# Hybrid layer: gated recurrence, pooling branch, and gated feed-forward, in fp32

A Trainium2 kernel in Tile, and a series of changes to it. Each change is traced through the code, then its result is given.

The kernel normalises 512 tokens and 16 meta tokens, transposes them into `nTh` and `nTl`, and multiplies them by weight blocks that are split into high and low F32R parts, with three matmuls per product. For each of four head groups, `hgrn` builds a score tile `scT` from blocks of size h = 1 to 64 and carries a state `S` between chunks, while `weave` interleaves the projections of other branches. The branches are merged, projected, normalised again and sent through the feed-forward part before the final norm is stored. Working tiles come from tagged pools (`g4` with 22 slots, `t5` with 8, `psh` with 3 PSUM banks, `psm` with 5). Tile derives all semaphores from the tile accesses and reuses a slot only when every access of its earlier tile is done.

## The inputs

The reference program's inputs, by name, type and shape:

~~~text
x: float32 [1, 512, 1024]
meta_tokens: float32 [16, 1024]
norm_mix_g: float32 [1, 1024]
w_in: float32 [1, 1024, 6656]
lb_raw: float32 [2, 1024]
hgrn_norm_g: float32 [1, 128]
pool_w: float32 [1, 4, 128, 128]
pool_scale: float32 [1, 512]
w_branch_a: float32 [1, 1024, 1024]
w_branch_b: float32 [1, 512, 1024]
w_out: float32 [1, 1024, 1024]
norm_ffn_g: float32 [1, 1024]
w_ffn_gate: float32 [1, 1024, 2816]
w_ffn_up: float32 [1, 1024, 2816]
w_ffn_down: float32 [1, 2816, 1024]
norm_final_g: float32 [1024]
~~~

## The kernel

This version passes the check below.

~~~python
from contextlib import ExitStack
import concourse.bass as bass
import concourse.tile as tile
from concourse import mybir
from concourse.masks import make_identity
from concourse._compat import with_exitstack
F32 = mybir.dt.float32
F32R = mybir.dt.float32r
I32 = mybir.dt.int32
AF = mybir.ActivationFunctionType
ALU = mybir.AluOpType
AX = mybir.AxisListType
P = 128
D = 1024
T = 512
NM = 16
TT = T + NM
KT = D // P
NH = 8
NG = 4
NC = T // P
POOL = 512
DFF = 2816
NF = DFF // P
EPS = 1e-6
O_Q, O_F, O_I, O_OG, O_P, O_GA, O_GB = 0, 1024, 2048, 3072, 4096, 4608, 5632
def f32(ap):
    return ap.bitcast(F32)
@with_exitstack
def hybrid_layer(ctx: ExitStack, tc: tile.TileContext, x, meta_tokens, norm_mix_g, w_in, lb_raw,
                 hgrn_norm_g, pool_w, pool_scale, w_branch_a, w_branch_b, w_out, norm_ffn_g,
                 w_ffn_gate, w_ffn_up, w_ffn_down, norm_final_g, out):
    nc = tc.nc
    cst = ctx.enter_context(tc.tile_pool(name="cst", bufs=1))
    wp = ctx.enter_context(tc.tile_pool(name="wp", bufs=3))
    big = ctx.enter_context(tc.tile_pool(name="big", bufs=1))
    g4 = ctx.enter_context(tc.tile_pool(name="g4", bufs=22))
    sm = ctx.enter_context(tc.tile_pool(name="sm", bufs=2))
    psm = ctx.enter_context(tc.tile_pool(name="psm", bufs=5, space=bass.MemoryType.PSUM))
    psh = ctx.enter_context(tc.tile_pool(name="psh", bufs=3, space=bass.MemoryType.PSUM))
    w_in = w_in[0]
    w_branch_a, w_branch_b, w_out = w_branch_a[0], w_branch_b[0], w_out[0]
    w_ffn_gate, w_ffn_up, w_ffn_down = w_ffn_gate[0], w_ffn_up[0], w_ffn_down[0]
    def g4t(name, dt=F32, shape=(P, 1024)):
        return g4.tile(list(shape), dt, tag="g4", name=name)
    def t5(name, cols=T):
        return sm.tile([P, TT], F32, tag="t5", name=name, bufs=8)[:, 0:cols]
    def bank(pool, name):
        return pool.tile([P, 512], F32, tag=pool.name, name=name)
    xt = []
    for c in range(NC):
        t = g4t(f"x{c}")
        xt.append(t)
    xm = g4t("xm")
    gmb = g4t("gmb")
    prow = cst.tile([32, P], F32, name="prow")
    pw = cst.tile([P, 4, P], F32, name="pw")
    def load_x(c):
        nc.sync.dma_start(xt[c], x[0, c * P:(c + 1) * P, :])
    ident = cst.tile([P, P], F32, name="ident")
    make_identity(nc, ident)
    mhalf = cst.tile([P, 4], F32, name="mhalf")
    nc.gpsimd.memset(mhalf, -0.5)
    mask = cst.tile([P, 5, 16], F32, name="mask")
    ones = cst.tile([P, 32], F32, name="ones")
    nc.vector.memset(ones, 1.0)
    maski = mask.bitcast(I32)
    def make_masks():
        for m, (h, step, hi) in enumerate(((1, 2, 0), (1, 2, 1), (2, 4, 1), (4, 8, 3), (8, 16, 7))):
            wide = sm.tile([P, 4, 16], F32, tag="mw", name=f"mw{m}", bufs=1)
            nc.gpsimd.memset(wide, 1.0)
            v = wide.rearrange("p c (b h) -> p c b h", h=h)
            for op_lo in (True, False):
                nc.gpsimd.affine_select(out=v, in_=v, compare_op=ALU.is_ge, fill=0.0, base=0 if op_lo else hi,
                                        pattern=[[-32, 4], [-step, 16 // h], [0, h]] if op_lo else
                                        [[32, 4], [step, 16 // h], [0, h]],
                                        channel_multiplier=1 if op_lo else -1)
            nc.vector.reduce_sum(mask[:, m, :], wide.rearrange("p c b -> p b c"), axis=AX.X)
    class Weights:
        def __init__(self):
            self.src, self.raw, self.parts, self.used = [], [], [], 0
        def add(self, src, kt, cols):
            self.src.append((src, kt, cols))
        def load(self, n):
            while len(self.raw) < min(n, len(self.src)):
                i = len(self.raw)
                src, kt, cols = self.src[i]
                raw = wp.tile([P, kt, cols], F32, tag="wr", name=f"wr{i}")
                nc.sync.dma_start(raw, src.rearrange("(k p) c -> p k c", p=P))
                self.raw.append(raw)
        def split(self, n):
            n = min(n, len(self.src))
            self.load(n)
            while len(self.parts) < n:
                self.high()
                self.low()
        def high(self):
            i = len(self.parts)
            _, kt, cols = self.src[i]
            h = wp.tile([P, kt, cols], F32R, tag="wh", name=f"wh{i}")
            nc.scalar.copy(out=h, in_=self.raw[i])
            self.parts.append([h])
        def low(self, eng=nc.vector):
            i = len(self.parts) - 1
            _, kt, cols = self.src[i]
            l = wp.tile([P, kt, cols], F32R, tag="wl", name=f"wl{i}")
            eng.tensor_sub(l, self.raw[i], f32(self.parts[i][0]))
            self.parts[i].append(l)
        def get(self, ahead=1):
            i = self.used
            self.used += 1
            self.split(i + 1 + ahead)
            self.load(i + 3 + ahead)
            return self.parts[i]
    W = Weights()
    def add_rows(w, rows, c0, cols, kn):
        for r in range(0, rows, kn * P):
            W.add(w[r:r + kn * P, c0:c0 + cols], kn, cols)
    def mm3(ps, sh, sl, mh, ml, first=True, last=True):
        nc.tensor.matmul(ps, sh, mh, start=first, stop=False)
        nc.tensor.matmul(ps, sh, ml, start=False, stop=False)
        nc.tensor.matmul(ps, sl, mh, start=False, stop=last)
    def rstd_of(ss, n, dim, name, rows=P):
        r = sm.tile([P, 4], F32, tag="rstd", name=name, bufs=6)
        nc.gpsimd.tensor_scalar(out=r[:rows, :n], in0=ss[:rows], scalar1=1.0 / dim, scalar2=EPS,
                                op0=ALU.mult, op1=ALU.add)
        nc.gpsimd.tensor_tensor(out=r[:rows, :n], in0=r[:rows, :n], in1=mhalf[:rows, :n], op=ALU.pow)
        return r
    def add_branch_b(j):
        add_rows(w_in, D, O_GB + j * 256, 256, 4)
        add_rows(w_branch_b, POOL, j * 256, 256, 4)
    def add_group(g):
        for o in (O_F, O_I, O_Q):
            add_rows(w_in, D, o + g * 256, 256, 4)
    add_group(0)
    for j in range(2):
        add_rows(w_in, D, O_P + j * 256, 256, 4)
    add_group(1)
    add_branch_b(0)
    add_branch_b(1)
    add_group(2)
    add_branch_b(2)
    add_group(3)
    add_branch_b(3)
    for j in range(4):
        add_rows(w_in, D, O_OG + j * 256, 256, 4)
    for j in range(4):
        add_rows(w_in, D, O_GA + j * 256, 256, 4)
        add_rows(w_branch_a, D, j * 256, 256, 4)
    for half in range(2):
        add_rows(w_out, D, half * 512, 512, 2)
    for j in range(NF // 2):
        add_rows(w_ffn_gate, D, j * 256, 256, 4)
        add_rows(w_ffn_up, D, j * 256, 256, 4)
    for half in range(2):
        add_rows(w_ffn_down, DFF, half * 512, 512, 2)
    nTh = big.tile([P, KT, TT], F32R, tag="bigA", name="nTh")
    nTl = big.tile([P, KT, TT], F32R, tag="bigB", name="nTl")
    def squares(src, rows, name):
        sq = g4t(f"sq_{name}")
        ss = sm.tile([P, 1], F32, tag="ss", name=f"ss_{name}", bufs=4)
        nc.scalar.activation(sq[:rows], src[:rows], AF.Square, accum_out=ss[:rows])
        return rstd_of(ss, 1, D, f"r_{name}", rows)
    def scale_rows(src, r, rows, gb, name):
        n = g4t(f"n_{name}")
        for q in range(2):
            qs = slice(q * 512, (q + 1) * 512)
            nc.vector.scalar_tensor_tensor(out=n[:rows, qs], in0=src[:rows, qs], scalar=r[:rows, 0:1],
                                           in1=gb[:rows, qs], op0=ALU.mult, op1=ALU.mult)
        return n
    def norm_rows(src, rows, gb, name):
        return scale_rows(src, squares(src, rows, name), rows, gb, name)
    def transposes(n, rows, name, q, pool=psh):
        ps = bank(pool, f"tp_{name}{q}")
        for j in range(4):
            k = 4 * q + j
            nc.tensor.transpose(ps[:, j * P:j * P + rows], n[:rows, k * P:(k + 1) * P],
                                ident[:rows, :rows])
        return ps.rearrange("p (k t) -> p k t", t=P)[:, :, :rows]
    def high_part(v, rows, th, col, q):
        nc.scalar.copy(out=th[:, 4 * q:4 * q + 4, col:col + rows], in_=v)
    def low_part(v, rows, th, tl, col, q):
        nc.vector.tensor_sub(tl[:, 4 * q:4 * q + 4, col:col + rows], v,
                             f32(th[:, 4 * q:4 * q + 4, col:col + rows]))
    def to_feature_major(n, rows, th, tl, col, name):
        for q in range(2):
            v = transposes(n, rows, name, q)
            high_part(v, rows, th, col, q)
            low_part(v, rows, th, tl, col, q)
    load_x(0)
    nc.sync.dma_start(gmb, norm_mix_g[0].partition_broadcast(P))
    load_x(1)
    W.load(1)
    nc.sync.dma_start(prow[0:16], lb_raw.rearrange("l (h p) -> (l h) p", p=P))
    nc.sync.dma_start(prow[16:20], pool_scale.rearrange("l (h p) -> (l h) p", p=P))
    nc.sync.dma_start(prow[20:21], hgrn_norm_g)
    nc.sync.dma_start(prow[21:29], norm_mix_g.rearrange("l (h p) -> (l h) p", p=P))
    load_x(2)
    W.load(2)
    nc.sync.dma_start(xm[:NM], meta_tokens)
    load_x(3)
    W.load(3)
    nc.sync.dma_start(pw, pool_w[0].rearrange("g c d -> c g d"))
    par = cst.tile([P, 29], F32, name="par")
    lmx = cst.tile([P, 8], F32, name="lmx")
    le = cst.tile([P, 16], F32, name="le")
    lb = cst.tile([P, 8], F32, name="lb")
    oml = cst.tile([P, 8], F32, name="oml")
    pscale = par[:, 16:20]
    hgain = par[:, 20:21]
    def load_parameters():
        pps = bank(psm, "pps")
        nc.tensor.transpose(pps[:, 0:29], prow[0:29, :], ident[0:29, 0:29])
        nc.vector.tensor_copy(par, pps[:, 0:29])
    def parameters():
        nc.vector.tensor_tensor(lmx, par[:, 0:8], par[:, 8:16], ALU.max)
        nc.vector.tensor_sub(le[:, 0:8], par[:, 0:8], lmx)
        nc.vector.tensor_sub(le[:, 8:16], par[:, 8:16], lmx)
        nc.scalar.activation(le, le, AF.Exp)
        nc.vector.tensor_add(oml, le[:, 0:8], le[:, 8:16])
        nc.vector.reciprocal(oml, oml)
        nc.vector.tensor_mul(lb, le[:, 0:8], oml)
        nc.vector.tensor_scalar(out=oml, in0=lb, scalar1=-1.0, scalar2=1.0, op0=ALU.mult, op1=ALU.add)
    NT = lambda k: (nTh[:, k, :], nTl[:, k, :])
    def pair(hs, ls):
        def f(k):
            ts = slice((k % 2) * T, (k % 2 + 1) * T)
            return hs[k // 2][:, ts], ls[k // 2][:, ts]
        return f
    def product(name, mov, nk, done, cuts=((0, T),)):
        pss = [[bank(psm, f"pj_{name}{j}{i}")[:, 0:b - a] for i, (a, b) in enumerate(cuts)] for j in range(2)]
        for k0 in range(0, nk, 4):
            wh, wl = W.get()
            for j in range(2):
                js = slice(j * P, (j + 1) * P)
                for k in range(4):
                    mh, ml = mov(k0 + k)
                    for ps, (a, b) in zip(pss[j], cuts):
                        mm3(ps, wh[:, k, js], wl[:, k, js], mh[:, a:b], ml[:, a:b],
                            k0 + k == 0, k0 + k == nk - 1)
                    yield
                if k0 + 4 == nk:
                    done(j, pss[j])
    CUT = 256
    METAS = ((0, CUT), (CUT, TT))
    oT = [None] * NG
    grp = [None] * NG
    def load_group(g, first=False):
        F, kk, qq = g4t(f"F{g}"), g4t(f"k{g}"), g4t(f"q{g}")
        Fm = sm.tile([P, 2, NM], F32, tag="Fm", name=f"Fm{g}")
        km = sm.tile([P, 2, NM], F32, tag="km", name=f"km{g}")
        vt = big.tile([P, D], F32, tag=f"tok{g}", name=f"v{g}")
        vm = sm.tile([NM, 2 * P], F32, tag="vm", name=f"vm{g}")
        grp[g] = F, kk, qq, Fm, km, vt, vm
        def f_done(hh, ps):
            hd = 2 * g + hh
            p0, p1 = ps
            fv = F[:, hh * T:(hh + 1) * T]
            nc.scalar.activation(fv[:, 0:CUT], p0, AF.Sigmoid)
            nc.scalar.activation(fv[:, CUT:T], p1[:, 0:T - CUT], AF.Sigmoid)
            nc.scalar.activation(Fm[:, hh, :], p1[:, T - CUT:TT - CUT], AF.Sigmoid)
            for t, o in ((fv, kk[:, hh * T:(hh + 1) * T]), (Fm[:, hh, :], km[:, hh, :])):
                nc.vector.tensor_scalar(out=t, in0=t, scalar1=oml[:, hd:hd + 1],
                                        scalar2=lb[:, hd:hd + 1], op0=ALU.mult, op1=ALU.add)
                nc.vector.tensor_scalar(out=o, in0=t, scalar1=-1.0, scalar2=1.0,
                                        op0=ALU.mult, op1=ALU.add)
        if first:
            yield from first_product(f_done)
        else:
            yield from product(f"f{g}", NT, KT, f_done, METAS)
        vT = []
        def v_done(hh, ps):
            t = t5(f"vT{g}{hh}", TT)
            nc.scalar.copy(out=t[:, 0:CUT], in_=ps[0])
            nc.scalar.copy(out=t[:, CUT:TT], in_=ps[1])
            vT.append(t)
        yield from product(f"v{g}", NT, KT, v_done, METAS)
        def q_done(hh, ps):
            sg = t5(f"sgq{g}{hh}")
            nc.scalar.activation(sg, ps[0], AF.Sigmoid)
            nc.vector.tensor_mul(qq[:, hh * T:(hh + 1) * T], ps[0], sg)
        for i, _ in enumerate(product(f"q{g}", NT, KT, q_done)):
            yield
            if i in (4, 5):
                pt = bank(psh, f"pvt{g}{i}")
                for c2 in range(2):
                    for hh in range(2):
                        c = 2 * (i - 4) + c2
                        nc.tensor.transpose(pt[:, c2 * 256 + hh * P:c2 * 256 + (hh + 1) * P],
                                            vT[hh][:, c * P:(c + 1) * P], ident)
                nc.scalar.copy(out=vt[:, (i - 4) * 512:(i - 3) * 512], in_=pt)
            elif i == 6:
                pt = bank(psh, f"pvm{g}")
                for hh in range(2):
                    nc.tensor.transpose(pt[:NM, hh * P:(hh + 1) * P], vT[hh][:, T:TT], ident)
                nc.vector.tensor_copy(vm, pt[:NM, 0:2 * P])
    def first_product(done):
        pss = [[bank(psm, f"pj_f0{j}{i}")[:, 0:b - a] for i, (a, b) in enumerate(METAS)] for j in range(2)]
        order = {mybir.EngineType.PE, mybir.EngineType.Activation, mybir.EngineType.DVE, mybir.EngineType.Pool}
        mk = tc.manual_schedule(engines=order)
        mk.__enter__()
        warm = bank(psh, "warm")
        for i in range(30):
            nc.tensor.transpose(warm[:, 0:P], ident, ident)
        def hl(v, rows, col, q):
            high_part(v, rows, nTh, col, q)
            low_part(v, rows, nTh, nTl, col, q)
        def part(i, b, passes=range(3)):
            a, e = METAS[i]
            h, l = W.parts[b]
            for p in passes:
                for j in range(2):
                    js = slice(j * P, (j + 1) * P)
                    for k in range(4):
                        mh, ml = NT(4 * b + k)
                        nc.tensor.matmul(pss[j][i], (h, l, h)[p][:, k, js], (mh, mh, ml)[p][:, a:e],
                                         start=b == 0 and p == 0 and k == 0, stop=b == 1 and p == 2 and k == 3)
        r0 = squares(xt[0], P, "x0")
        r1 = squares(xt[1], P, "x1")
        n0 = scale_rows(xt[0], r0, P, gmb, "x0")
        v00 = transposes(n0, P, "x0", 0)
        v01 = transposes(n0, P, "x0", 1)
        high_part(v00, P, nTh, 0, 0)
        high_part(v01, P, nTh, 0, 1)
        n1 = scale_rows(xt[1], r1, P, gmb, "x1")
        low_part(v00, P, nTh, nTl, 0, 0)
        low_part(v01, P, nTh, nTl, 0, 1)
        W.high()
        W.low(nc.gpsimd)
        hl(transposes(n1, P, "x1", 0), P, P, 0)
        hl(transposes(n1, P, "x1", 1), P, P, 1)
        r2 = squares(xt[2], P, "x2")
        load_parameters()
        part(0, 0)
        W.high()
        W.low()
        n2_ = scale_rows(xt[2], r2, P, gmb, "x2")
        r3 = squares(xt[3], P, "x3")
        rm = squares(xm, NM, "m")
        part(0, 1, (0, 1))
        n3 = scale_rows(xt[3], r3, P, gmb, "x3")
        nm_ = g4t("n_m")
        nc.vector.tensor_scalar(out=nm_[:NM], in0=xm[:NM], scalar1=rm[:NM, 0:1], scalar2=None, op0=ALU.mult)
        v20 = transposes(n2_, P, "x2", 0)
        v21 = transposes(n2_, P, "x2", 1)
        high_part(v20, P, nTh, 2 * P, 0)
        high_part(v21, P, nTh, 2 * P, 1)
        part(0, 1, (2,))
        mt = g4t("mt")[:, 0:KT * NM].rearrange("p (k t) -> p k t", t=NM)
        tm = bank(psh, "tp_m").rearrange("p (k t) -> p k t", t=NM)[:, 0:KT, :]
        for k in range(KT):
            nc.tensor.transpose(tm[:, k, :], nm_[:NM, k * P:(k + 1) * P], ident[:NM, :NM])
        nc.vector.tensor_tensor(mt, tm, par[:, 21:29].unsqueeze(2).to_broadcast([P, KT, NM]), ALU.mult)
        nc.scalar.copy(out=nTh[:, :, T:TT], in_=mt)
        low_part(v20, P, nTh, nTl, 2 * P, 0)
        low_part(v21, P, nTh, nTl, 2 * P, 1)
        hl(transposes(n3, P, "x3", 0), P, 3 * P, 0)
        hl(transposes(n3, P, "x3", 1), P, 3 * P, 1)
        nc.vector.tensor_sub(nTl[:, :, T:TT], mt, f32(nTh[:, :, T:TT]))
        parameters()
        W.high()
        W.low()
        part(1, 0)
        part(1, 1)
        W.used = 2
        W.load(5)
        for j in range(2):
            done(j, pss[j])
        make_masks()
        mk.__exit__(None, None, None)
        yield
    def halves(ap, h):
        v = ap.rearrange("p (b two h) -> p b two h", two=2, h=h)
        return v[:, :, 0, :], v[:, :, 1, :]
    def totals(t, h, n, out):
        a, b = halves(t, 1)
        nc.vector.tensor_mul(out, a[:, :, 0], b[:, :, 0])
    def widen(t, h, k, q=None):
        a, b = halves(t, 1)
        if q is not None:
            q1 = halves(q, h)[1]
            nc.vector.tensor_tensor(q1, q1, a.to_broadcast(list(q1.shape)), ALU.mult)
        k0 = halves(k, h)[0]
        nc.vector.tensor_tensor(k0, k0, b.to_broadcast(list(k0.shape)), ALU.mult)
    def hgrn(g):
        F, kk, qq, Fm, km, vt, vm = grp[g]
        scT, Q, tt = g4t(f"scT{g}"), g4t(f"Q{g}"), g4t(f"tt{g}")
        tot = {1: F}
        off = 0
        for h in (2, 4, 8, 16, 32, 64, 128):
            tot[h] = tt[:, off:off + 1024 // h]
            off += 1024 // h
        nc.vector.tensor_mul(Q, qq, F)
        M2 = g4t(f"M2{g}").rearrange("p (w c) -> p w c", c=32)
        dS = t5(f"dS{g}", 256).rearrange("p (i c) -> p i c", c=32)
        E = t5(f"E{g}")
        qe, qo = halves(qq, 1)
        ke = halves(kk, 1)[0]
        nc.vector.tensor_mul(E, qe[:, :, 0], ke[:, :, 0])
        nc.scalar.copy(out=M2[:, :, 0:16], in_=qo[:, :, 0].rearrange("p (w b) -> p w b", b=16))
        totals(F, 1, 1024, tot[2])
        kmf = km.rearrange("p a m -> p (a m)")
        tm = Fm.rearrange("p a m -> p (a m)")
        for h in (1, 2, 4, 8):
            widen(tm, h, kmf)
            if h < 8:
                t2 = sm.tile([P, 16 // h], F32, tag="tm", name=f"tm{g}_{h}")
                totals(tm, h, 32 // h, t2)
                tm = t2
        yield
        sc4 = scT.rearrange("p (i c) -> p i c", c=P)
        nc.gpsimd.memset(scT, 0.0)
        wins = [(i, c) for i in range(8) for c in range(4)]
        def masked(m, h):
            return maski[:, m, :].rearrange("p (b h) -> p b h", h=h).unsqueeze(1).to_broadcast([P, 8, 16 // h, h])
        for h in (1, 2, 4, 8, 16, 32, 64):
            ps = bank(psh, f"psc{g}_{h}")
            if h == 1:
                for c in range(4):
                    nc.tensor.matmul(ps[32 * c:32 * c + 32, 0:P], ones, E.rearrange(
                        "p (i w b) -> p i w b", i=8, w=4)[:, :, c, :], start=True, stop=True)
            elif h <= 8:
                n = 32 if h == 2 else 16
                for i, c in wins:
                    o = (4 * i + c) * 32
                    mv = M2[:, 4 * i + c, :] if h == 2 else halves(Q[:, o:o + 32], h)[1]
                    nc.tensor.matmul(ps[32 * c:32 * c + 32, i * n:(i + 1) * n], kk[:, o:o + 32], mv,
                                     start=True, stop=True)
            else:
                for i in range(8):
                    for b in range(0, P, 2 * h):
                        o = i * P + b
                        nc.tensor.matmul(ps[b:b + h, i * h:(i + 1) * h], kk[:, o:o + h],
                                         Q[:, o + h:o + 2 * h], start=True, stop=True)
            if h == 4:
                pk = bank(psh, f"pkm{g}")
                for hh in range(2):
                    nc.tensor.transpose(pk[:NM, hh * P:(hh + 1) * P], km[:, hh, :], ident)
                kmT = sm.tile([NM, 2 * P], F32, tag="kmT", name=f"kmT{g}", bufs=1)
                nc.vector.tensor_copy(kmT, pk[:NM, 0:2 * P])
            if h == 16:
                pS = bank(psh, f"pS{g}")
                for hh in range(2):
                    hs = slice(hh * P, (hh + 1) * P)
                    nc.tensor.matmul(pS[:, hs], kmT[:, hs], vm[:, hs], start=True, stop=True)
                S = sm.tile([P, 2 * P], F32, tag="S", name=f"S{g}_0", bufs=5)
                nc.vector.tensor_copy(S, pS[:, 0:2 * P])
                Ss = [S]
            widen(tot[h], h, kk, Q)
            if h > 1:
                totals(tot[h], h, 1024 // h, tot[2 * h])
            if h == 1:
                nc.scalar.copy(out=M2[:, :, 16:32].rearrange("p w (b h) -> p w b h", h=2),
                               in_=halves(Q, 2)[1].rearrange("p (w b) h -> p w b h", b=8))
                nc.vector.tensor_tensor(dS[:, :, 0:32:2], ps[:, 0:P].rearrange("p (i b) -> p i b", i=8),
                                        mask[:, 0, :].unsqueeze(1).to_broadcast([P, 8, 16]), ALU.mult)
            elif h <= 8:
                v = ps[:, 0:256 if h == 2 else P].rearrange("p (i c) -> p i c", i=8)
                if h == 2:
                    nc.vector.tensor_tensor(dS[:, :, 1:32:2], v[:, :, 0:16],
                                            mask[:, 1, :].unsqueeze(1).to_broadcast([P, 8, 16]), ALU.mult)
                    v = v[:, :, 16:32]
                nc.vector.copy_predicated(
                    dS.rearrange("p i (b two h) -> p i b two h", two=2, h=h)[:, :, :, 1, :],
                    masked({2: 2, 4: 3, 8: 4}[h], h), v.rearrange("p i (b h) -> p i b h", h=h))
                if h == 8:
                    for c in range(4):
                        nc.scalar.copy(out=sc4[32 * c:32 * c + 32, :, 32 * c:32 * c + 32],
                                       in_=dS[32 * c:32 * c + 32])
            else:
                for b in range(0, P, 2 * h):
                    nc.scalar.copy(out=sc4[b:b + h, :, b + h:b + 2 * h],
                                   in_=ps[b:b + h, 0:8 * h].rearrange("p (i c) -> p i c", i=8))
            yield
        khT = g4t(f"khT{g}")
        pt = [bank(psh, f"pkt{g}_{i}") for i in range(2)]
        for c in range(3):
            for hh in range(2):
                nc.tensor.transpose(pt[c // 2][:, (c % 2) * 256 + hh * P:(c % 2) * 256 + (hh + 1) * P],
                                    kk[:, hh * T + c * P:hh * T + (c + 1) * P], ident)
        nc.scalar.copy(out=khT[:, 0:512], in_=pt[0])
        nc.scalar.copy(out=khT[:, 512:768], in_=pt[1][:, 0:256])
        yield
        pU = [bank(psh, f"pU{g}_{i}") for i in range(2)]
        for c in range(3):
            for hh in range(2):
                nc.tensor.matmul(pU[c // 2][:, (c % 2) * 256 + hh * P:(c % 2) * 256 + (hh + 1) * P],
                                 khT[:, c * 256 + hh * P:c * 256 + (hh + 1) * P],
                                 vt[:, c * 256 + hh * P:c * 256 + (hh + 1) * P], start=True, stop=True)
        for c in range(3):
            S2 = sm.tile([P, 2 * P], F32, tag="S", name=f"S{g}_{c + 1}", bufs=5)
            for hh in range(2):
                hs = slice(hh * P, (hh + 1) * P)
                e = hh * 4 + c
                nc.vector.scalar_tensor_tensor(
                    out=S2[:, hs], in0=Ss[c][:, hs], scalar=tot[128][:, e:e + 1],
                    in1=pU[c // 2][:, (c % 2) * 256 + hh * P:(c % 2) * 256 + (hh + 1) * P],
                    op0=ALU.mult, op1=ALU.add)
            Ss.append(S2)
        yield
        on = g4t(f"on{g}")
        for cp in range(2):
            po = bank(psh, f"po{g}_{cp}")
            for c2 in range(2):
                c = 2 * cp + c2
                for hh in range(2):
                    dst = po[:, c2 * 256 + hh * P:c2 * 256 + (hh + 1) * P]
                    ts = slice(hh * T + c * P, hh * T + (c + 1) * P)
                    nc.tensor.matmul(dst, Q[:, ts], Ss[c][:, hh * P:(hh + 1) * P], start=True, stop=False)
                    nc.tensor.matmul(dst, scT[:, ts], vt[:, c * 256 + hh * P:c * 256 + (hh + 1) * P],
                                     start=False, stop=True)
            sq = t5(f"osq{g}_{cp}")
            nc.scalar.activation(sq, po, AF.Square)
            ss = sm.tile([P, 4], F32, tag="oss", name=f"oss{g}_{cp}")
            nc.vector.reduce_sum(ss, sq.rearrange("p (i e) -> p i e", e=P), axis=AX.X)
            r = rstd_of(ss, 4, P, f"or{g}_{cp}")
            nc.vector.tensor_tensor(on[:, cp * 512:(cp + 1) * 512].rearrange("p (i e) -> p i e", e=P),
                                    po.rearrange("p (i e) -> p i e", e=P),
                                    r[:, 0:4].unsqueeze(2).to_broadcast([P, 4, P]), ALU.mult)
        yield
        og = g4t(f"oT{g}")
        for hh in range(2):
            pt = bank(psh, f"pot{g}_{hh}")
            for c in range(4):
                nc.tensor.transpose(pt[:, c * P:(c + 1) * P], on[:, c * 256 + hh * P:c * 256 + (hh + 1) * P], ident)
            nc.scalar.activation(og[:, hh * T:(hh + 1) * T], pt, AF.Copy, scale=hgain)
        oT[g] = og
    ybh, ybl, mB = [None] * 2, [None] * 2, [None] * 4
    pls = [None] * 4
    def pool_sums(i):
        def p_done(j, ps):
            g = 2 * i + j
            win = 2 << g
            p0, p1 = ps
            u = t5(f"u{g}", TT)
            nc.scalar.copy(out=u[:, NM:NM + CUT], in_=p0)
            nc.scalar.copy(out=u[:, NM + CUT:TT], in_=p1[:, 0:T - CUT])
            nc.scalar.copy(out=u[:, 0:NM], in_=p1[:, T - CUT:TT - CUT])
            s, lo = u, 0
            for e in range(g + 1):
                st = 1 << e
                lo2 = lo + st if e < g else NM
                s2 = t5(f"us{g}_{e}", TT)
                nc.vector.tensor_add(s2[:, lo2:TT], s[:, lo2:TT], s[:, lo2 - st:TT - st])
                s, lo = s2, lo2
            pl = t5(f"pl{g}")
            nc.vector.scalar_tensor_tensor(out=pl, in0=s[:, NM:TT], scalar=1.0 / win, in1=u[:, NM:TT],
                                           op0=ALU.mult, op1=ALU.subtract)
            pls[g] = pl
        yield from product(f"p{i}", NT, KT, p_done, METAS)
    def pool_mix(i):
        ybh[i], ybl[i] = g4t(f"ybh{i}", F32R), g4t(f"ybl{i}", F32R)
        for j in range(2):
            g = 2 * i + j
            py = bank(psm, f"py{g}")
            nc.tensor.matmul(py, pw[:, g, :], pls[g], start=True, stop=True)
            yh = ybh[i][:, j * T:(j + 1) * T]
            nc.scalar.activation(yh, py, AF.Copy, scale=pscale[:, g:g + 1])
            nc.vector.scalar_tensor_tensor(out=ybl[i][:, j * T:(j + 1) * T], in0=py,
                                           scalar=pscale[:, g:g + 1], in1=f32(yh),
                                           op0=ALU.mult, op1=ALU.subtract)
            yield
    def gates(name):
        sgs = []
        def done(i, ps):
            sg = t5(f"sg{name}{i}")
            nc.scalar.activation(sg, ps[0], AF.Sigmoid)
            sgs.append(sg)
        return sgs, done
    def branch_b(j):
        sgs, done = gates(f"b{j}")
        yield from product(f"gb{j}", NT, KT, done)
        mB[j] = g4t(f"mB{j}")
        yield from product(f"b{j}", pair(ybh, ybl), 4, lambda i, ps: nc.vector.tensor_mul(
            mB[j][:, i * T:(i + 1) * T], ps[0], sgs[i]))
    yah, yal = [None] * 4, [None] * 4
    def gate_a(j):
        yah[j], yal[j] = g4t(f"yah{j}", F32R), g4t(f"yal{j}", F32R)
        def done(i, ps):
            sg, ya = t5(f"sgo{j}{i}"), t5(f"ya{j}{i}")
            ts = slice(i * T, (i + 1) * T)
            nc.scalar.activation(sg, ps[0], AF.Sigmoid)
            nc.vector.tensor_mul(ya, ps[0], sg)
            nc.vector.tensor_mul(ya, ya, oT[j][:, ts])
            nc.scalar.copy(out=yah[j][:, ts], in_=ya)
            nc.vector.tensor_sub(yal[j][:, ts], ya, f32(yah[j][:, ts]))
        yield from product(f"og{j}", NT, KT, done)
    def chain(*gens):
        for s in gens:
            yield from s
    def run(gen):
        for _ in gen:
            pass
    def weave(a, b, n):
        for _ in a:
            for _ in range(n):
                next(b, None)
        run(b)
    run(load_group(0, True))
    weave(hgrn(0), chain(pool_sums(0), pool_sums(1), pool_mix(0), load_group(1)), 7)
    weave(hgrn(1), chain(pool_mix(1), branch_b(0), branch_b(1), load_group(2)), 9)
    weave(hgrn(2), chain(branch_b(2), load_group(3)), 6)
    weave(hgrn(3), chain(branch_b(3), gate_a(0), gate_a(1), gate_a(2)), 6)
    run(gate_a(3))
    mh, ml = [None] * 4, [None] * 4
    def merge(j):
        sgs, done = gates(f"a{j}")
        yield from product(f"ga{j}", NT, KT, done)
        mh[j], ml[j] = g4t(f"mh{j}", F32R), g4t(f"ml{j}", F32R)
        def a_done(i, ps):
            ts = slice(i * T, (i + 1) * T)
            m = t5(f"m{j}{i}")
            nc.vector.tensor_mul(m, ps[0], sgs[i])
            nc.vector.tensor_add(m, m, mB[j][:, ts])
            nc.scalar.copy(out=mh[j][:, ts], in_=m)
            nc.vector.tensor_sub(ml[j][:, ts], m, f32(mh[j][:, ts]))
        yield from product(f"a{j}", pair(yah, yal), KT, a_done)
    for j in range(4):
        run(merge(j))
    def token_major(nk, st, evac, name, together=3, cut=False):
        nb = nk // 2
        for half in range(2):
            halved = cut and half == 1
            ps = [bank(psm, f"p{name}{half}_{c}") for c in range(NC)]
            p2 = bank(psh, f"p{name}_h") if halved else None
            def part(c, b, w, ends=None):
                if ends is None and halved and c == NC - 1:
                    part(c, b, w, (0, 256))
                    part(c, b, w, (256, 512))
                    return
                a, e = ends or (0, 512)
                pt = (p2 if a > 0 else ps[c])[:, 0:e - a]
                for k in range(2):
                    kk = 2 * b + k
                    sh, sl = st(kk)
                    cs = slice(c * P, (c + 1) * P)
                    first, last = kk == 0, kk == nk - 1
                    nc.tensor.matmul(pt, sh[:, cs], w[0][:, k, a:e], start=first, stop=False)
                    nc.tensor.matmul(pt, sh[:, cs], w[1][:, k, a:e], start=False, stop=False)
                    nc.tensor.matmul(pt, sl[:, cs], w[0][:, k, a:e], start=False, stop=last)
            nl = together if half == 1 else 1
            for b in range(nb - nl):
                w = W.get()
                for c in range(NC):
                    part(c, b, w)
            ws = [W.get(min(1, nl - 1 - i)) for i in range(nl)]
            for c in range(NC):
                if halved and c == NC - 1:
                    for a, pt in ((0, ps[c]), (256, p2)):
                        for i in range(nl):
                            part(c, nb - nl + i, ws[i], (a, a + 256))
                        evac(half, c, pt, a, a + 256)
                    break
                for i in range(nl):
                    part(c, nb - nl + i, ws[i])
                evac(half, c, ps[c])
    h1, xr = [], []
    for c in range(NC):
        t = g4t(f"xr{c}")
        nc.sync.dma_start(t, x[0, c * P:(c + 1) * P, :])
        xr.append(t)
        h1.append(big.tile([P, D], F32, tag=f"tok{c}", name=f"h1_{c}"))
    gfb = g4t("gfb")
    nc.sync.dma_start(gfb, norm_ffn_g[0].partition_broadcast(P))
    n2h = big.tile([P, KT, TT], F32R, tag="bigA", name="n2h")
    n2l = big.tile([P, KT, TT], F32R, tag="bigB", name="n2l")
    n2 = [None] * NC
    def ev_out(half, c, ps):
        hs = slice(half * 512, (half + 1) * 512)
        nc.vector.tensor_add(h1[c][:, hs], ps, xr[c][:, hs])
        if half == 1:
            n2[c] = norm_rows(h1[c], P, gfb, f"h{c}")
            if c > 0:
                to_feature_major(n2[c - 1], P, n2h, n2l, (c - 1) * P, f"h{c - 1}")
    token_major(KT, pair(mh, ml), ev_out, "o")
    N2 = lambda k: (n2h[:, k, :], n2l[:, k, :])
    hidh, hidl = [], []
    for j in range(NF // 2):
        sgs = []
        def g_done(i, ps):
            sg = t5(f"sf{j}{i}")
            nc.scalar.activation(sg, ps[0], AF.Silu)
            sgs.append(sg)
        if j == 0:
            ws = [W.get(1 - i) for i in range(2)]
            pss = [bank(psm, f"pj_fg0{i}") for i in range(2)]
            for a in (0, 256):
                if a:
                    to_feature_major(n2[3], P, n2h, n2l, 3 * P, "h3")
                for i in range(2):
                    for k in range(KT):
                        w, cs = ws[k // 4], slice(i * P, (i + 1) * P)
                        mv, lv = N2(k)
                        mm3(pss[i][:, a:a + 256], w[0][:, k % 4, cs], w[1][:, k % 4, cs],
                            mv[:, a:a + 256], lv[:, a:a + 256], k == 0, k == KT - 1)
            for i in range(2):
                g_done(i, [pss[i]])
        else:
            run(product(f"fg{j}", N2, KT, g_done))
        hidh.append(g4t(f"hidh{j}", F32R))
        hidl.append(g4t(f"hidl{j}", F32R))
        def u_done(i, ps):
            ts = slice(i * T, (i + 1) * T)
            hv = t5(f"hv{j}{i}")
            nc.vector.tensor_mul(hv, ps[0], sgs[i])
            nc.scalar.copy(out=hidh[j][:, ts], in_=hv)
            nc.vector.tensor_sub(hidl[j][:, ts], hv, f32(hidh[j][:, ts]))
        run(product(f"fu{j}", N2, KT, u_done))
    gnb = big.tile([P, D], F32, tag="bigA", name="gnb")
    nc.sync.dma_start(gnb, norm_final_g.partition_broadcast(P))
    fss = [cst.tile([P, 3], F32, name=f"fss{c}") for c in range(NC)]
    def finish(c, i):
        ss = sm.tile([P, 1], F32, tag="ss", name=f"fs{c}", bufs=4)
        nc.vector.tensor_add(ss, fss[c][:, 0:1], fss[c][:, i:i + 1])
        r = rstd_of(ss, 1, D, f"fr{c}")
        for q in range(2):
            qs = slice(q * 512, (q + 1) * 512)
            if q == 0 and c == NC - 1:
                nc.scalar.activation(h1[c][:, qs], h1[c][:, qs], AF.Copy, scale=r[:, 0:1])
            else:
                nc.vector.scalar_tensor_tensor(out=h1[c][:, qs], in0=h1[c][:, qs], scalar=r[:, 0:1],
                                               in1=gnb[:, qs], op0=ALU.mult, op1=ALU.mult)
            nc.sync.dma_start(out[0, c * P:(c + 1) * P, qs], h1[c][:, qs])
    def ev_down(half, c, ps, a=0, e=512):
        hs = slice(half * 512 + a, half * 512 + e)
        nc.vector.tensor_add(h1[c][:, hs], ps[:, 0:e - a], h1[c][:, hs])
        sq = t5(f"fsq{half}{c}{a}", e - a)
        i = 0 if half == 0 else 1 if a == 0 else 2
        nc.scalar.activation(sq, h1[c][:, hs], AF.Square, accum_out=fss[c][:, i:i + 1])
        if half == 0:
            if c == NC - 1:
                nc.vector.tensor_mul(h1[c][:, 0:512], h1[c][:, 0:512], gnb[:, 0:512])
        elif c < NC - 2:
            finish(c, 1)
        elif c == NC - 1 and a == 0:
            finish(c - 1, 1)
            nc.vector.tensor_add(fss[c][:, 0:1], fss[c][:, 0:1], fss[c][:, 1:2])
        elif c == NC - 1:
            finish(c, 2)
    token_major(NF, pair(hidh, hidl), ev_down, "d", cut=True)
_INS = ['x', 'meta_tokens', 'norm_mix_g', 'w_in', 'lb_raw', 'hgrn_norm_g', 'pool_w', 'pool_scale',
        'w_branch_a', 'w_branch_b', 'w_out', 'norm_ffn_g', 'w_ffn_gate', 'w_ffn_up', 'w_ffn_down',
        'norm_final_g']
_OUTS = [((1, 512, 1024), 'float32')]
def kernel(**inputs):
    import numpy as _np
    import concourse.bacc as _bacc
    import concourse.tile as _tile
    from concourse import mybir as _mybir
    from concourse.bass_utils import run_bass_kernel_spmd as _run
    nc = _bacc.Bacc("TRN2", target_bir_lowering=False, num_devices=1)
    arrays, args = {}, []
    for name in _INS:
        a = _np.ascontiguousarray(inputs[name])
        arrays[f"in_{name}_dram"] = a
        args.append(nc.dram_tensor(f"in_{name}_dram", a.shape, _mybir.dt.from_np(a.dtype), kind="ExternalInput").ap())
    for i, (shape, dtype) in enumerate(_OUTS):
        dt = _mybir.dt.from_np(_np.dtype(dtype))
        args.append(nc.dram_tensor(f"out_{i}_dram", shape, dt, kind="ExternalOutput").ap())
    with _tile.TileContext(nc) as tc:
        hybrid_layer(tc, *args)
    r = _run(nc, [arrays], core_ids=[0])
    got = tuple(r.results[0][f"out_{i}_dram"] for i in range(len(_OUTS)))
    return got[0]
~~~

## The check

Each version is built for the chip and then run in the instruction-level simulator with its race detector on. The run must end, and the outputs must be finite and agree with the reference within bounds. A version can fail by a data race (a PSUM bank conflict among them), a semaphore race, a deadlock, NaN or inf, wrong values, a read of memory that it has not written, or a refusal by the build. The simulator fills memory that was never written with NaN and refuses most reads of bytes that still belong to an earlier tile. Tile gives a tile its slot at its first write; tiles of one tag take their slots in the order in which the code first writes them, while other ready work may be reordered; a deadlock over slots is found when the kernel is built.

## Change 1, to the kernel above

This one passes the check and is taken as given; a later change starts from it.

~~~diff
--- before.py
+++ after.py
@@ -393,10 +393,14 @@
         nc.vector.tensor_mul(Q, qq, F)
         M2 = g4t(f"M2{g}").rearrange("p (w c) -> p w c", c=32)
         dS = t5(f"dS{g}", 256).rearrange("p (i c) -> p i c", c=32)
-        E = t5(f"E{g}")
+        E, Ehl = t5(f"E{g}"), g4t(f"Ehl{g}", F32R)
+        Eh, El = Ehl[:, 0:T], Ehl[:, T:2 * T]
         qe, qo = halves(qq, 1)
         ke = halves(kk, 1)[0]
+        per = lambda ap: ap.rearrange("p (i b) h -> p i b h", i=8)
         nc.vector.tensor_mul(E, qe[:, :, 0], ke[:, :, 0])
+        nc.scalar.copy(out=Eh, in_=E)
+        nc.vector.tensor_sub(El, E, f32(Eh))
         nc.scalar.copy(out=M2[:, :, 0:16], in_=qo[:, :, 0].rearrange("p (w b) -> p w b", b=16))
         totals(F, 1, 1024, tot[2])
         kmf = km.rearrange("p a m -> p (a m)")
~~~

## Change 2, on top of change 1

~~~diff
--- before.py
+++ after.py
@@ -421,10 +421,13 @@
             ps = bank(psh, f"psc{g}_{h}")
             if h == 1:
                 for c in range(4):
-                    nc.tensor.matmul(ps[32 * c:32 * c + 32, 0:P], ones, E.rearrange(
-                        "p (i w b) -> p i w b", i=8, w=4)[:, :, c, :], start=True, stop=True)
-            elif h <= 8:
+                    for e, first in ((Eh, True), (El, False)):
+                        nc.tensor.matmul(ps[32 * c:32 * c + 32, 0:P], ones[:, 0:32],
+                                         e.rearrange("p (i w b) -> p i w b", i=8, w=4)[:, :, c, :],
+                                         start=first, stop=not first)
+            elif h <= 16:
                 n = 32 if h == 2 else 16
+                lo = 16 if h == 16 else 32
                 for i, c in wins:
                     o = (4 * i + c) * 32
                     mv = M2[:, 4 * i + c, :] if h == 2 else halves(Q[:, o:o + 32], h)[1]
@@ -466,8 +469,8 @@
                     v = v[:, :, 16:32]
                 nc.vector.copy_predicated(
                     dS.rearrange("p i (b two h) -> p i b two h", two=2, h=h)[:, :, :, 1, :],
-                    masked({2: 2, 4: 3, 8: 4}[h], h), v.rearrange("p i (b h) -> p i b h", h=h))
-                if h == 8:
+                    masked({2: 2, 4: 3, 8: 4, 16: 5}[h], h), v.rearrange("p i (b h) -> p i b h", h=h))
+                if h == 16:
                     for c in range(4):
                         nc.scalar.copy(out=sc4[32 * c:32 * c + 32, :, 32 * c:32 * c + 32],
                                        in_=dS[32 * c:32 * c + 32])
~~~

The change feeds the h == 1 matmuls from `Eh` and `El` in turn, sends h == 16 through the windowed matmuls, and moves the copy of `dS` into `sc4` under `h == 16`. Two things are to be checked: whether the dtype of `ones` may be paired with the F32R `Eh` and `El` in one matmul, and whether the copy of `dS` into `sc4` is executed for some h.

`ones` is made by `cst.tile([P, 32], F32, name="ones")`, and no line of the diff alters it. `Eh` and `El` are halves of `Ehl`, a `g4` tile of dtype F32R. The new h == 1 call passes `ones[:, 0:32]` as the stationary operand and `e.rearrange(...)` as the moving one, with no bitcast on either. One matmul thus gets F32 on one side and F32R on the other. The build demands the identical dtype on both sides of a matmul with such an operand, so it refuses the call when `hgrn(0)` is traced, at h == 1, c == 0, with `Eh`.

The copy of `dS` into `sc4` holds a second fault. `if h == 16:` stands inside the evacuation's `elif h <= 8:`, which this diff leaves unchanged, so h there is 2, 4 or 8 and the copy is never issued. The 16 × 16 diagonal blocks of `scT` would keep the zeros of `nc.gpsimd.memset(scT, 0.0)` and give wrong values. That would show only in a run, and the build stops before one.

Verdict: the build refuses it.

Result: the version was refused by the build.

~~~text
AssertionError: matmul: lhsT has dtype dt.float32 and rhs dt.float32r; when either input is float32 or float32r both must have the same dtype (the compiler back end fails NEFF generation with NCC_IBIR034 "Mixing of 32-bit and non-32-bit Matmult inputs not supported"); tensor_copy one operand into a tile of the other's dtype
  line 768, in kernel: hybrid_layer(tc, *args)
  line 607, in hybrid_layer: weave(hgrn(0), chain(pool_sums(0), pool_sums(1), pool_mix(0), load_group(1)), 7)
  line 602, in weave: for _ in a:
  line 425, in hgrn: nc.tensor.matmul(ps[32 * c:32 * c + 32, 0:P], ones[:, 0:32],
~~~

## Change 3, to the kernel above

~~~diff
--- before.py
+++ after.py
@@ -61,7 +61,7 @@
     make_identity(nc, ident)
     mhalf = cst.tile([P, 4], F32, name="mhalf")
     nc.gpsimd.memset(mhalf, -0.5)
-    mask = cst.tile([P, 5, 16], F32, name="mask")
+    mask = cst.tile([P, 6, 16], F32, name="mask")
     ones = cst.tile([P, 32], F32, name="ones")
     nc.vector.memset(ones, 1.0)
     maski = mask.bitcast(I32)
@@ -419,12 +419,13 @@
                 for c in range(4):
                     nc.tensor.matmul(ps[32 * c:32 * c + 32, 0:P], ones, E.rearrange(
                         "p (i w b) -> p i w b", i=8, w=4)[:, :, c, :], start=True, stop=True)
-            elif h <= 8:
+            elif h <= 16:
                 n = 32 if h == 2 else 16
+                lo = 16 if h == 16 else 32
                 for i, c in wins:
                     o = (4 * i + c) * 32
                     mv = M2[:, 4 * i + c, :] if h == 2 else halves(Q[:, o:o + 32], h)[1]
-                    nc.tensor.matmul(ps[32 * c:32 * c + 32, i * n:(i + 1) * n], kk[:, o:o + 32], mv,
+                    nc.tensor.matmul(ps[32 * c:32 * c + lo, i * n:(i + 1) * n], kk[:, o:o + lo], mv,
                                      start=True, stop=True)
             else:
                 for i in range(8):
@@ -454,7 +455,7 @@
                                in_=halves(Q, 2)[1].rearrange("p (w b) h -> p w b h", b=8))
                 nc.vector.tensor_tensor(dS[:, :, 0:32:2], ps[:, 0:P].rearrange("p (i b) -> p i b", i=8),
                                         mask[:, 0, :].unsqueeze(1).to_broadcast([P, 8, 16]), ALU.mult)
-            elif h <= 8:
+            elif h <= 16:
                 v = ps[:, 0:256 if h == 2 else P].rearrange("p (i c) -> p i c", i=8)
                 if h == 2:
                     nc.vector.tensor_tensor(dS[:, :, 1:32:2], v[:, :, 0:16],
@@ -462,8 +463,8 @@
                     v = v[:, :, 16:32]
                 nc.vector.copy_predicated(
                     dS.rearrange("p i (b two h) -> p i b two h", two=2, h=h)[:, :, :, 1, :],
-                    masked({2: 2, 4: 3, 8: 4}[h], h), v.rearrange("p i (b h) -> p i b h", h=h))
-                if h == 8:
+                    masked({2: 2, 4: 3, 8: 4, 16: 5}[h], h), v.rearrange("p i (b h) -> p i b h", h=h))
+                if h == 16:
                     for c in range(4):
                         nc.scalar.copy(out=sc4[32 * c:32 * c + 32, :, 32 * c:32 * c + 32],
                                        in_=dS[32 * c:32 * c + 32])
~~~

The change gives `mask` six planes, handles h == 16 in the windowed matmuls with 16 output rows per window, and merges it into `dS` by `copy_predicated` before the copy into `sc4`. Two things are to be checked: whether every plane of `mask` that `masked` returns has been written by `make_masks`, and whether `copy_predicated` at h == 16 reads only partitions of `ps` that the matmuls wrote.

`mask` now has six planes of 16 columns, while the loop in `make_masks` still enumerates five tuples, ending at `(8, 16, 7)`. Its only write, `nc.vector.reduce_sum(mask[:, m, :], ...)`, therefore covers m = 0 to 4. At h == 16 the evacuation takes `elif h <= 16:` and `masked({2: 2, 4: 3, 8: 4, 16: 5}[h], h)` returns a view of `maski[:, 5, :]`, the bitcast of plane 5. No line has written those 16 columns. `copy_predicated` in `hgrn(0)` reads them as its predicate, which is a read of unwritten SBUF. On a chip too, stray bits would decide which scores enter `dS`.

The second place is also broken. With `lo = 16`, the matmuls write `ps[32 * c:32 * c + lo, ...]`, 64 of 128 partitions, while `v` is taken from `ps[:, 0:P]`, all 128. The same `copy_predicated` is the first reader of both. Its predicate stands before its data in the call, and the unwritten plane of `mask` is where the run stops.

Verdict: it reads memory that it has not written, or goes out of bounds.

Result: the version read memory that it had not written, or went out of bounds.

~~~text
RuntimeError: Attempt to read data for sbuf tensor mask_91 (id: 16) accessed memory that's uninitialized
~~~

## Change 4, to the kernel above

~~~diff
--- before.py
+++ after.py
@@ -15,6 +15,7 @@
 T = 512
 NM = 16
 TT = T + NM
+TR = 576
 KT = D // P
 NH = 8
 NG = 4
@@ -154,8 +155,8 @@
         add_rows(w_ffn_up, D, j * 256, 256, 4)
     for half in range(2):
         add_rows(w_ffn_down, DFF, half * 512, 512, 2)
-    nTh = big.tile([P, KT, TT], F32R, tag="bigA", name="nTh")
-    nTl = big.tile([P, KT, TT], F32R, tag="bigB", name="nTl")
+    nTh = big.tile([P, KT, TR], F32R, tag="bigA", name="nTh")
+    nTl = big.tile([P, KT, TR], F32R, tag="bigB", name="nTl")
     def squares(src, rows, name):
         sq = g4t(f"sq_{name}")
         ss = sm.tile([P, 1], F32, tag="ss", name=f"ss_{name}", bufs=4)
@@ -201,7 +202,7 @@
     load_x(3)
     W.load(3)
     nc.sync.dma_start(pw, pool_w[0].rearrange("g c d -> c g d"))
-    par = cst.tile([P, 29], F32, name="par")
+    par = cst.tile([P, 93], F32, name="par")
     lmx = cst.tile([P, 8], F32, name="lmx")
     le = cst.tile([P, 16], F32, name="le")
     lb = cst.tile([P, 8], F32, name="lb")
@@ -211,7 +212,7 @@
     def load_parameters():
         pps = bank(psm, "pps")
         nc.tensor.transpose(pps[:, 0:29], prow[0:29, :], ident[0:29, 0:29])
-        nc.vector.tensor_copy(par, pps[:, 0:29])
+        nc.vector.tensor_copy(par[:, 0:29], pps[:, 0:29])
     def parameters():
         nc.vector.tensor_tensor(lmx, par[:, 0:8], par[:, 8:16], ALU.max)
         nc.vector.tensor_sub(le[:, 0:8], par[:, 0:8], lmx)
@@ -221,7 +222,7 @@
         nc.vector.reciprocal(oml, oml)
         nc.vector.tensor_mul(lb, le[:, 0:8], oml)
         nc.vector.tensor_scalar(out=oml, in0=lb, scalar1=-1.0, scalar2=1.0, op0=ALU.mult, op1=ALU.add)
-    NT = lambda k: (nTh[:, k, :], nTl[:, k, :])
+    NT = lambda k: (nTh[:, k, 0:TT], nTl[:, k, 0:TT])
     def pair(hs, ls):
         def f(k):
             ts = slice((k % 2) * T, (k % 2 + 1) * T)
@@ -427,11 +428,13 @@
                     nc.tensor.matmul(ps[32 * c:32 * c + 32, i * n:(i + 1) * n], kk[:, o:o + 32], mv,
                                      start=True, stop=True)
             else:
+                m = min(h, 32)
                 for i in range(8):
                     for b in range(0, P, 2 * h):
                         o = i * P + b
-                        nc.tensor.matmul(ps[b:b + h, i * h:(i + 1) * h], kk[:, o:o + h],
-                                         Q[:, o + h:o + 2 * h], start=True, stop=True)
+                        for a in range(0, h, m):
+                            nc.tensor.matmul(ps[b + a:b + a + m, i * h:(i + 1) * h], kk[:, o + a:o + a + m],
+                                             Q[:, o + h:o + 2 * h], start=True, stop=True)
             if h == 4:
                 pk = bank(psh, f"pkm{g}")
                 for hh in range(2):
@@ -662,8 +665,8 @@
         h1.append(big.tile([P, D], F32, tag=f"tok{c}", name=f"h1_{c}"))
     gfb = g4t("gfb")
     nc.sync.dma_start(gfb, norm_ffn_g[0].partition_broadcast(P))
-    n2h = big.tile([P, KT, TT], F32R, tag="bigA", name="n2h")
-    n2l = big.tile([P, KT, TT], F32R, tag="bigB", name="n2l")
+    n2h = big.tile([P, KT, T], F32R, tag="bigA", name="n2h")
+    n2l = big.tile([P, KT, T], F32R, tag="bigB", name="n2l")
     n2 = [None] * NC
     def ev_out(half, c, ps):
         hs = slice(half * 512, (half + 1) * 512)
~~~

The change widens `nTh` and `nTl` to 576 columns and `par` to 93, narrows `n2h` and `n2l` to 512, and splits the matmuls for h above 8 into pieces of at most 32 rows. Two things are to be checked: whether SBUF holds the larger `bigA`, `bigB` and `par`, and whether the pieces write exactly the rows of `ps` that the copies into `sc4` read.

Per partition, `bigA` and `bigB` each take 8 × 576 × 4 = 18,432 bytes and `par` takes 372. `big` holds 53,248 with its four `tok` tiles, `g4` 22 × 4,096 = 90,112, `wp` 9 × 4,096 = 36,864, `sm` 26,128 and `cst` 4,116. The sum is 210,468, and rounding small tiles to 32 bytes adds 348. The Trainium skill's page on SBUF leaves about 208 KiB, so all fits. The added columns are never read: `NT` stops at `TT`, `par` is used up to column 29, and users of `n2h` stop at 512.

`m = min(h, 32)` gives a single piece for h of 16 and 32, the same matmul as before. For h == 64, b is 0 and a is 0 and 32: rows 0–31 and 32–63, from `kk[:, o + a:o + a + m]`, in columns `i * h:(i + 1) * h`. Eight i fill `ps[0:64, 0:512]`, exactly what the copy into `sc4` reads. Each piece is a whole product; the skill's PSUM page says `first_mm` clears status bits, not data, so no piece harms another.

Verdict: it passes the check.

Result: the version passed the check.

## Change 5, to the kernel above

~~~diff
--- before.py
+++ after.py
@@ -61,12 +61,12 @@
     make_identity(nc, ident)
     mhalf = cst.tile([P, 4], F32, name="mhalf")
     nc.gpsimd.memset(mhalf, -0.5)
-    mask = cst.tile([P, 5, 16], F32, name="mask")
+    mask = cst.tile([P, 6, 16], F32, name="mask")
     ones = cst.tile([P, 32], F32, name="ones")
     nc.vector.memset(ones, 1.0)
     maski = mask.bitcast(I32)
     def make_masks():
-        for m, (h, step, hi) in enumerate(((1, 2, 0), (1, 2, 1), (2, 4, 1), (4, 8, 3), (8, 16, 7))):
+        for m, (h, step, hi) in enumerate(((1, 2, 0), (1, 2, 1), (2, 4, 1), (4, 8, 3), (8, 16, 7), (16, 32, 15))):
             wide = sm.tile([P, 4, 16], F32, tag="mw", name=f"mw{m}", bufs=1)
             nc.gpsimd.memset(wide, 1.0)
             v = wide.rearrange("p c (b h) -> p c b h", h=h)
@@ -419,12 +419,13 @@
                 for c in range(4):
                     nc.tensor.matmul(ps[32 * c:32 * c + 32, 0:P], ones, E.rearrange(
                         "p (i w b) -> p i w b", i=8, w=4)[:, :, c, :], start=True, stop=True)
-            elif h <= 8:
+            elif h <= 16:
                 n = 32 if h == 2 else 16
+                lo = 16 if h == 16 else 32
                 for i, c in wins:
                     o = (4 * i + c) * 32
                     mv = M2[:, 4 * i + c, :] if h == 2 else halves(Q[:, o:o + 32], h)[1]
-                    nc.tensor.matmul(ps[32 * c:32 * c + 32, i * n:(i + 1) * n], kk[:, o:o + 32], mv,
+                    nc.tensor.matmul(ps[32 * c:32 * c + lo, i * n:(i + 1) * n], kk[:, o:o + lo], mv,
                                      start=True, stop=True)
             else:
                 for i in range(8):
@@ -462,8 +463,8 @@
                     v = v[:, :, 16:32]
                 nc.vector.copy_predicated(
                     dS.rearrange("p i (b two h) -> p i b two h", two=2, h=h)[:, :, :, 1, :],
-                    masked({2: 2, 4: 3, 8: 4}[h], h), v.rearrange("p i (b h) -> p i b h", h=h))
-                if h == 8:
+                    masked({2: 2, 4: 3, 8: 4, 16: 5}[h], h), v.rearrange("p i (b h) -> p i b h", h=h))
+                if h == 16:
                     for c in range(4):
                         nc.scalar.copy(out=sc4[32 * c:32 * c + 32, :, 32 * c:32 * c + 32],
                                        in_=dS[32 * c:32 * c + 32])
~~~

The change adds a sixth `mask` plane, computes h == 16 in the windowed matmuls with 16 output rows per window, and puts the copy of `dS` into `sc4` under `h == 16`. Two things are to be checked: whether the copy of `dS` into `sc4` lies on a path that h == 16 takes, and whether the h == 16 results lie in `ps` where the code that evacuates them reads.

The evacuation in `hgrn` still branches as `if h == 1:`, `elif h <= 8:` and `else:`; the diff raises the bound to 16 only for the matmuls. The `copy_predicated` and the new `if h == 16:` stand inside `elif h <= 8:`, where h is 2, 4 or 8. The condition is false in each trip, so the copy from `dS` to `sc4` is never issued for any group.

At h == 16 the windowed matmuls write `ps[32 * c:32 * c + lo, i * n:(i + 1) * n]` with lo = n = 16. The `else` branch reads `ps[b:b + h, 0:8 * h]` for b = 0, 32, 64, 96, the same rows and columns, so this place holds and the block beside each diagonal is right.

The first place decides. `nc.gpsimd.memset(scT, 0.0)` zeroes `scT`, and h = 16, 32 and 64 fill only blocks `sc4[b:b + h, :, b + h:b + 2 * h]`. The 16 × 16 diagonal blocks stay zero. In `po` every token loses the keys of its own block of 16, its own key included, and the output is finite and wrong.

Verdict: it gives wrong values.

Result: the version gave wrong values.

~~~text
output 0 (1, 512, 1024): relative error 9.946e-01 (under 2e-2 is asked for); farthest at (0, 71, 946): 14.464017868041992 for -31.131534576416016
~~~

## Change 6, to the kernel above

~~~diff
--- before.py
+++ after.py
@@ -61,12 +61,12 @@
     make_identity(nc, ident)
     mhalf = cst.tile([P, 4], F32, name="mhalf")
     nc.gpsimd.memset(mhalf, -0.5)
-    mask = cst.tile([P, 5, 16], F32, name="mask")
+    mask = cst.tile([P, 6, 16], F32, name="mask")
     ones = cst.tile([P, 32], F32, name="ones")
     nc.vector.memset(ones, 1.0)
     maski = mask.bitcast(I32)
     def make_masks():
-        for m, (h, step, hi) in enumerate(((1, 2, 0), (1, 2, 1), (2, 4, 1), (4, 8, 3), (8, 16, 7))):
+        for m, (h, step, hi) in enumerate(((1, 2, 0), (1, 2, 1), (2, 4, 1), (4, 8, 3), (8, 16, 7), (16, 32, 15))):
             wide = sm.tile([P, 4, 16], F32, tag="mw", name=f"mw{m}", bufs=1)
             nc.gpsimd.memset(wide, 1.0)
             v = wide.rearrange("p c (b h) -> p c b h", h=h)
@@ -419,12 +419,13 @@
                 for c in range(4):
                     nc.tensor.matmul(ps[32 * c:32 * c + 32, 0:P], ones, E.rearrange(
                         "p (i w b) -> p i w b", i=8, w=4)[:, :, c, :], start=True, stop=True)
-            elif h <= 8:
+            elif h <= 16:
                 n = 32 if h == 2 else 16
+                lo = 16 if h == 16 else 32
                 for i, c in wins:
                     o = (4 * i + c) * 32
                     mv = M2[:, 4 * i + c, :] if h == 2 else halves(Q[:, o:o + 32], h)[1]
-                    nc.tensor.matmul(ps[32 * c:32 * c + 32, i * n:(i + 1) * n], kk[:, o:o + 32], mv,
+                    nc.tensor.matmul(ps[32 * c:32 * c + lo, i * n:(i + 1) * n], kk[:, o:o + lo], mv,
                                      start=True, stop=True)
             else:
                 for i in range(8):
@@ -454,7 +455,7 @@
                                in_=halves(Q, 2)[1].rearrange("p (w b) h -> p w b h", b=8))
                 nc.vector.tensor_tensor(dS[:, :, 0:32:2], ps[:, 0:P].rearrange("p (i b) -> p i b", i=8),
                                         mask[:, 0, :].unsqueeze(1).to_broadcast([P, 8, 16]), ALU.mult)
-            elif h <= 8:
+            elif h <= 16:
                 v = ps[:, 0:256 if h == 2 else P].rearrange("p (i c) -> p i c", i=8)
                 if h == 2:
                     nc.vector.tensor_tensor(dS[:, :, 1:32:2], v[:, :, 0:16],
@@ -462,8 +463,8 @@
                     v = v[:, :, 16:32]
                 nc.vector.copy_predicated(
                     dS.rearrange("p i (b two h) -> p i b two h", two=2, h=h)[:, :, :, 1, :],
-                    masked({2: 2, 4: 3, 8: 4}[h], h), v.rearrange("p i (b h) -> p i b h", h=h))
-                if h == 8:
+                    masked({2: 2, 4: 3, 8: 4, 16: 5}[h], h), v.rearrange("p i (b h) -> p i b h", h=h))
+                if h == 16:
                     for c in range(4):
                         nc.scalar.copy(out=sc4[32 * c:32 * c + 32, :, 32 * c:32 * c + 32],
                                        in_=dS[32 * c:32 * c + 32])
~~~

The change adds and builds a sixth `mask` plane, computes h == 16 in the windowed matmuls with 16 output rows per window, and merges it into `dS` before the copy into `sc4`. Two things are to be checked: whether `mask[:, 5, :]` selects only the first 16 partitions of each 32, and whether every partition of `ps` that `copy_predicated` reads at h == 16 was written for that tile.

For plane 5 the tuple is `(16, 32, 15)`. The two `affine_select` calls keep p - 32c >= 0 and 15 - p + 32c >= 0, and `reduce_sum` over c leaves 1 where p modulo 32 is below 16 and 0 elsewhere. So `mask[:, 5, :]` is written, and it selects the first 16 partitions of each 32.

At h == 16, `lo` is 16, and the matmuls write `ps[32 * c:32 * c + lo, ...]` for c = 0 to 3: 64 partitions. The Trainium skill's PSUM page states that the inactive partitions of a written quadrant keep their data. `v` is `ps[:, 0:P]`, so `copy_predicated` reads all 128 partitions. In `hgrn(0)` this `ps` is the sixth tile of `psh`, after four score tiles and `pk`, and `psh` has 3 slots. It lies in a used bank, where partitions 16–31 of each 32 still hold an earlier tile's bytes; the h == 1 tile, for one, fills all 128 partitions of columns 0 to 127.

The simulator refuses such a read. On a chip the zero predicate would keep those stale values out of `dS`, so only the simulator's rule is broken.

Verdict: it reads memory that it has not written, or goes out of bounds.

Result: the version read memory that it had not written, or went out of bounds.

~~~text
RuntimeError: Attempt to read data for psum tensor psc0_16_1093 (id: 44) accessed memory that's potentially conflicting with
  - psc0_1_718 (line 49, id: 29)
~~~

## Change 7, on top of change 4

~~~diff
--- before.py
+++ after.py
@@ -155,8 +155,8 @@
         add_rows(w_ffn_up, D, j * 256, 256, 4)
     for half in range(2):
         add_rows(w_ffn_down, DFF, half * 512, 512, 2)
-    nTh = big.tile([P, KT, TR], F32R, tag="bigA", name="nTh")
-    nTl = big.tile([P, KT, TR], F32R, tag="bigB", name="nTl")
+    nTh = big.tile([P, KT, TT], F32R, tag="bigA", name="nTh")
+    nTl = big.tile([P, KT, TT], F32R, tag="bigB", name="nTl")
     def squares(src, rows, name):
         sq = g4t(f"sq_{name}")
         ss = sm.tile([P, 1], F32, tag="ss", name=f"ss_{name}", bufs=4)
~~~

The change narrows `nTh` and `nTl` from `TR` to `TT` columns, leaving `NT` with its 0:TT slices and `n2h` and `n2l` at `T` columns. Two things are to be checked: whether every write and read of `nTh` and `nTl` stays within `TT` columns, and whether the `bigA` and `bigB` slots still hold `n2h`, `n2l` and `gnb` in their turn.

`TT` is 512 + 16 = 528. In `first_product` the token writes of `nTh` and `nTl` start at columns 0, `P`, `2 * P` and `3 * P` and are 128 wide, so they end at 512. The meta columns are written as `nTh[:, :, T:TT]` and `nTl[:, :, T:TT]`, 512 to 527. Together they fill the narrowed tile exactly. All matmul reads go through `NT`, whose slice `0:TT` is now the full width, and then through `METAS`, ending at `TT`, or `(0, T)`. Nothing names a column beyond 527.

With `nTh` at 8 × 528 × 4 = 16,896 bytes, the `bigA` slot is 16,896; `n2h` needs 8 × 512 × 4 = 16,384 and `gnb` 4,096. `n2l` needs 16,384 of `bigB`, also 16,896. Each tag has one buffer, taken in turn. The last reads of `nTh` and `nTl` are in `merge(3)`, before `ev_out` first writes `n2h` and `n2l`. The last read of `n2h` is in the `fu` product of j = 10, before the DMA into `gnb`. Each wait is thus on work that stands earlier in the code.

Verdict: it passes the check.

Result: the version passed the check.
